# A change to a kernel

A Trainium2 kernel in raw Bass. Each change is traced through the code before it is run; then its result is given, and at the end why.

## The inputs

From the reference program:

~~~python
D_MODEL = 1024
BATCH = 1
SEQ = 512
DEPTH = 2
HEAD_DIM = 64
D_MIX = D_MODEL
D_FF = 2816
PLE_DIM = 256
ROPE_THETA = 10000.0
LN_EPS = 1e-5
RMS_EPS = 1e-6
NEG_INF = -1e30
LOG_FLOOR = 1e-30
ATTN_QBLK = 128
NSA_WIDTH = D_MIX // 4
NSA_HEADS = NSA_WIDTH // HEAD_DIM
NSA_KV = 1
CMP_LEN = 32
CMP_STRIDE = 16
CMP_HID = 256
SEL_BLOCK = 64
SEL_TOPN = 16
SEL_FORCE = 1e4
NSA_WINDOW = 512
NSA_QBLK = SEL_BLOCK
SWA_WIDTH = D_MIX // 4
SWA_HEADS = SWA_WIDTH // HEAD_DIM
SWA_KV = 2
SWA_WINDOW = 128
HGRN_WIDTH = D_MIX // 2
HGRN_HEADS = 4
HGRN_DIM = HGRN_WIDTH // HGRN_HEADS
HGRN_CHUNK = 64
N_IN = (NSA_WIDTH + 6 * NSA_KV * HEAD_DIM + 3 * NSA_HEADS
        + SWA_WIDTH + 2 * SWA_KV * HEAD_DIM + 4 * HGRN_WIDTH)
kernel_name = 'hybrid_nsa_swa_hgrn2_macaron_deepnorm'
_drawn_inputs = setup_inputs
def setup_inputs(seed: int = 0) -> dict:
    key = jax.random.key(seed)
    ks = jax.random.split(key, 20)
    f32 = jnp.float32
    beta = (8.0 * DEPTH) ** -0.25
    def nrm(k, shape, scale):
        return jax.random.normal(k, shape, f32) * scale
    return {
        'x': nrm(ks[0], (BATCH, SEQ, D_MODEL), 1.0),
        'p': nrm(ks[1], (DEPTH, BATCH, SEQ, PLE_DIM), 1.0),
        'ln_g': 1.0 + nrm(ks[2], (DEPTH, 3, D_MODEL), 0.02),
        'ln_b': nrm(ks[3], (DEPTH, 3, D_MODEL), 0.02),
        'ffn_w_gu': nrm(ks[4], (DEPTH, 2, D_MODEL, 2 * D_FF), D_MODEL ** -0.5),
        'ffn_w_down': nrm(ks[5], (DEPTH, 2, D_FF, D_MODEL), beta * D_FF ** -0.5),
        'w_in': nrm(ks[6], (DEPTH, D_MODEL, N_IN), D_MODEL ** -0.5),
        'w_out': nrm(ks[7], (DEPTH, D_MIX, D_MODEL), beta * D_MIX ** -0.5),
        'cmp_pos': nrm(ks[8], (DEPTH, CMP_LEN, HEAD_DIM), 0.1),
        'cmp_k_w1': nrm(ks[9], (DEPTH, CMP_LEN * HEAD_DIM, CMP_HID), (CMP_LEN * HEAD_DIM) ** -0.5),
        'cmp_k_w2': nrm(ks[10], (DEPTH, CMP_HID, HEAD_DIM), CMP_HID ** -0.5),
        'cmp_v_w1': nrm(ks[11], (DEPTH, CMP_LEN * HEAD_DIM, CMP_HID), (CMP_LEN * HEAD_DIM) ** -0.5),
        'cmp_v_w2': nrm(ks[12], (DEPTH, CMP_HID, HEAD_DIM), CMP_HID ** -0.5),
        'swa_sinks': nrm(ks[13], (DEPTH, SWA_HEADS), 0.5),
        'hgrn_lb_raw': nrm(ks[14], (DEPTH, HGRN_WIDTH), 0.1),
        'hgrn_norm_g': 1.0 + nrm(ks[15], (DEPTH, HGRN_WIDTH), 0.02),
        'ple_w': nrm(ks[16], (DEPTH, PLE_DIM, D_MODEL), beta * PLE_DIM ** -0.5),
        'ple_gate_w': nrm(ks[17], (DEPTH, D_MODEL, D_MODEL), D_MODEL ** -0.5),
        'ple_gate_b': nrm(ks[18], (DEPTH, D_MODEL), 0.02),
    }
def setup_inputs(seed=0):
    import zlib
    import numpy as np
    out = dict(_drawn_inputs(seed))
    spreads = {}
    factors = {'cmp_pos': 7.947,
     'cmp_k_w1': 4.628,
     'cmp_k_w2': 4.836,
     'swa_sinks': 8.0,
     'hgrn_lb_raw': 4.548,
     'hgrn_norm_g': 8.0,
     'ple_gate_b': 8.0}
    for name, (base, spread) in spreads.items():
        noise = np.random.default_rng([zlib.crc32(name.encode()), seed]).standard_normal(out[name].shape)
        drawn = base * np.exp(spread * noise) if base else spread * noise
        out[name] = __import__('jax').numpy.asarray(drawn.astype(out[name].dtype))
    for name, factor in factors.items():
        out[name] = (out[name] * factor).astype(out[name].dtype)
    return out
~~~

## The kernel

This version passes the check below. Parts that the changes do not touch are left out, as marked.

~~~python
from contextlib import ExitStack
import numpy as np
import concourse.bass as bass
from concourse import mybir
F32 = mybir.dt.float32
F32R = mybir.dt.float32r
BF16 = mybir.dt.bfloat16
ALU = mybir.AluOpType
ACT = mybir.ActivationFunctionType
AX = mybir.AxisListType
P = 128
D_MODEL, SEQ, DEPTH, D_FF, PLE_DIM = 1024, 512, 2, 2816, 256
HEAD_DIM, NSA_HEADS, SWA_HEADS, HGRN_HEADS = 64, 4, 4, 4
CMP_LEN, CMP_STRIDE, CMP_HID = 32, 16, 256
N_CMP = (SEQ - CMP_LEN) // CMP_STRIDE + 1
DT = D_MODEL // P
FT = D_FF // P
QT = SEQ // P
PT_ = PLE_DIM // P
KT = DT
# ... lines 21 to 27 left out
RAW, SPLIT = 3, 4
SBUF_BEGIN, SBUF_END = 16512, 229344
LEVELS, FINE = 7, 4
T_Q, T_CMP, T_KK, T_VV, T_GATE, T_SQ, T_SK, T_SV, T_HQ, T_HF, T_HI, T_HG = 0, 2, 3, 4, 5, 6, 8, 9, 10, 14, 18, 22
# ... lines 32 to 63 left out
def build(nc, x, p, ln_g, ln_b, ffn_w_gu, ffn_w_down, w_in, w_out, cmp_pos, cmp_k_w1, cmp_k_w2, cmp_v_w1,
          cmp_v_w2, swa_sinks, hgrn_lb_raw, hgrn_norm_g, ple_w, ple_gate_w, ple_gate_b, consts_d, rope_d, out):
    with ExitStack() as whole:
        def place(at, name, shape, dt=F32):
            tile = nc.alloc_sbuf_tensor_at(name, shape, dt, offset=at[0])
            at[0] += (2 if dt == BF16 else 4) * int(np.prod(shape[1:]))
            at[0] += -at[0] % 32
            assert at[0] <= SBUF_END
            return tile
        ps = whole.enter_context(nc.psum_tensor("banks", [P, 8, 512], F32))
# ... lines 74 to 84 left out
        whi = place(low, "w_hi", [P, SPLIT, KT, P], F32R)
        wlo = place(low, "w_lo", [P, SPLIT, KT, P], F32R)
        STAGE_END = high[0]
        xhi = place(high, "xhi", [P, DT, SEQ], F32R)
        xT = place(high, "xT", [P, DT, SEQ])
        par = place(high, "par", [P, P])
        xsum = place(high, "xsum", [P, SEQ])
        shift = place(high, "shift", [P, SEQ])
        xlo = place(high, "xlo", [P, DT, SEQ], F32R)
# ... lines 94 to 100 stand in the diff
                "misc_in": 16 * 3, "aux_in": 16 * 3, "rope_in": 16 * 2, "made": 4, "out_act": 16, "out_dve": 10,
                "a0": 4, "d0": 4, "a1": 4, "d1": 4, "d2": 4, "negated": 4, "lev_exp": 8, "a2": 4, "d3": 4, "c_mm": 16, "att_done": 16,
                "b4_mm": 17, "b4_out": 17, "st_mm": 12, "st_out": 12, "att_mm": 4, "pv_done": 16, "o_raw": 4, "sq_done": 4, "ms_mm": 4,
                "ms_out": 4, "rs_act": 4, "o_done": 4, "pos_turned": 1, "pos_out": 1, "blk_zero": 1, "blk_done": 2,
                "rope_swap": 24, "rope_step": 6, "rope_out": 6, "swapped": 4,
                "sv_turned": 1, "sv_out": 1, "gate_turned": 1, "gates_raw": 1, "gates_in": 1, "hg_gated": 4, "hg_hi": 4, "hg_lo": 4,
# ... lines 107 to 110 left out
        sems = {name: nc.alloc_semaphore(name) for name in SIZE}
# ... lines 112 to 115 left out
        def upto(name, i, n):
            size = SIZE[name]
            if isinstance(size, int):
                return sems[name], size * i + n
            return sems[name], (i // len(size)) * sum(size) + sum(size[:i % len(size)]) + n
        steps = {"dve": 0, "act": 0}
        def then(eng, which, ins):
            ins.then_inc(sems[f"{which}_step"], 1)
            steps[which] += 1
            eng.wait_ge(sems[f"{which}_step"], steps[which])
        def piece_of(w, layer, k0, kt, c0, n=P):
            return w[layer].rearrange("(t p) n -> p t n", p=P)[:, k0:k0 + kt, c0:c0 + n]
        stream, split_at, first_of, cmp_at = [], [], {}, {}
        def add(src, kt, n=P, split=True, cmp=None):
# ... lines 130 to 134 left out
        for layer in range(DEPTH):
# ... lines 136 to 172 left out
        def load_piece(sp, c):
            src, kt, n, _n, of_cmp = stream[c]
            if c >= RAW:
                _s, _k, _w, before, cmp = stream[c - RAW]
                if cmp is None:
                    sp.wait_ge(sems["lo_done"], before + 1)
# ... lines 179 to 197 left out
        def split_hi(act, n):
# ... lines 199 to 202 left out
            if n >= SPLIT:
                act.wait_ge(sems["mm_done"], n - SPLIT + 1)
            act.activation(part_view(whi, n), raw_view(c).rearrange("p k n -> p (k n)"), ACT.Copy).then_inc(sems["hi_done"], 1)
        def split_lo(dve, n):
# ... lines 207 to 209 left out
            dve.tensor_tensor(part_view(wlo, n), raw_view(split_at[n]).rearrange("p k n -> p (k n)"), part_view(whi, n),
                              ALU.subtract).then_inc(sems["lo_done"], 1)
        def ahead(s):
            return (4, 5) if s == 3 else (6, 7) if s == 4 else (s + 3,)
        def three(pe, bank, w_hi, w_lo, x_hi, x_lo, first, last):
            pe.matmul(bank, w_hi, x_hi, start=first, stop=False)
            pe.matmul(bank, w_hi, x_lo, start=False, stop=False)
            return pe.matmul(bank, w_lo, x_hi, start=False, stop=last)
        def multiply(pe, n, bank, hi, lo, first=True, last=True, ks=None, ready=None, finish=True):
            kt = stream[split_at[n]][1]
            ks = range(kt) if ks is None else ks
            pe.wait_ge(sems["lo_done"], n + 1)
            slot = n % SPLIT
            for i, k in enumerate(ks):
                if ready:
                    ready(k)
                mm = three(pe, ps[:, bank, :], whi[:, slot, k, :], wlo[:, slot, k, :], hi(k), lo(k),
# ... lines 227 to 232 stand in the diff
            for k in range(DT + 1):
                if k < DT:
                    pe.wait_ge(*upto("x_hi", layer, k + 1))
                    for u in range(3):
                        slot = (n + u) % SPLIT
                        pe.matmul(ps[:, banks[u], :], whi[:, slot, k, :], xhi[:, k, :], start=(k == 0), stop=False)
                        pe.matmul(ps[:, banks[u], :], wlo[:, slot, k, :], xhi[:, k, :], start=False, stop=False)
                if k:
                    pe.wait_ge(*upto("x_lo", layer, k))
                    for u in range(3):
                        slot = (n + u) % SPLIT
                        mm = pe.matmul(ps[:, banks[u], :], whi[:, slot, k - 1, :], xlo[:, k - 1, :], start=False, stop=(k == DT))
                        if k == DT:
                            mm.then_inc(sems["mm_done"], 1)
        HALVES = (slice(0, SEQ // 2), slice(SEQ // 2, SEQ))
        def multiply_halves(pe, n, banks, i, behind=None):
            for h, cols in enumerate(HALVES):
                x_hi, x_lo = ("x_hi_a", "x_hi_b")[h], ("x_lo_a", "x_lo_b")[h]
                for k in range(DT + 1):
                    if k < DT:
                        pe.wait_ge(*upto(x_hi, i, k + 1))
                        for u in range(3):
                            if h == 0 and k == 0:
                                pe.wait_ge(sems["lo_done"], n + u + 1)
# ... lines 257 to 259 left out
                    if k:
                        pe.wait_ge(*upto(x_lo, i, k))
                        for u in range(3):
                            slot = (n + u) % SPLIT
                            mm = pe.matmul(ps[:, banks[u], cols], whi[:, slot, k - 1, :], xlo[:, k - 1, cols], start=False, stop=(k == DT))
                            if h == 1 and k == DT:
                                mm.then_inc(sems["mm_done"], 1)
# ... lines 267 to 292 left out
        def tile_act(act, i, h, j):
            layer, which, cols = i // 3, i % 3, HALVES[h]
            scaled, x_hi, affine = (("scaled_a", "x_hi_a", "affine_a"), ("scaled_b", "x_hi_b", "affine_b"))[h]
# ... lines 296 to 315 left out
            dve.tensor_tensor(xT[:, j, cols], xT[:, j, cols], ps[:, (6, 7)[h], cols], ALU.subtract).then_inc(sems["dve_step"], 1)
# ... lines 317 to 320 left out
            dve.wait_ge(sems["dve_step"], centred)
            dve.tensor_tensor(xT[:, j, cols], xT[:, j, cols], xsum[:, cols], ALU.mult).then_inc(sems[("scaled_a", "scaled_b")[h]], 1)
        def low_dve(dve, i, h, j):
            cols = HALVES[h]
            affine, x_hi, x_lo = (("affine_a", "x_hi_a", "x_lo_a"), ("affine_b", "x_hi_b", "x_lo_b"))[h]
# ... lines 326 to 372 left out
        UP = 2 * FT
        def ffn_of(layer, half):
            return 2 * layer + half, 3 * layer + 2 * half, first_of["ffn", layer, half]
        def ffn_pe(pe, layer, half):
# ... lines 377 to 383 left out
            last = n0 + UP + 3 * (DT - 1)
# ... lines 385 to 396 left out
            for j in range(DT - 1):
                for part, (k0, kt) in enumerate(DOWN):
# ... lines 399 to 404 left out
                    multiply(pe, n0 + UP + 3 * j + part, 4 + j % 2, lambda k: hhi[:, k0 + k, :], lambda k: hlo[:, k0 + k, :],
                             first=(part == 0), last=(part == 2), ready=ready if j == 0 and part == 2 else None)
# ... lines 407 to 417 left out
                pe.wait_ge(sems["lo_done"], last + part + 1)
# ... lines 419 to 425 left out
            mm.then_inc(sems["half_mm"], 1)
# ... lines 427 to 432 left out
            last_tile(0, 4, b_, range(3, DT)).then_inc(sems["mm_done"], 1)
            last_tile(1, 4, b_, range(DT)).then_inc(sems["mm_done"], 1)
            pe.wait_ge(*upto("v_out", i, 1))
            pe.matmul(ps[:, 7, b_], mean_w[:], xsum[:, b_], start=True, stop=False)
            last_tile(2, 4, b_, range(DOWN[2][1])).then_inc(sems["mm_done"], 1)
# ... lines 438 to 450 left out
                act.wait_ge(sems["mm_done"], n0 + 2 * q + 1)
# ... lines 452 to 487 left out
                act.activation(sq_f[(DT - 1) % 2][:, HALVES[h]], xT[:, DT - 1, HALVES[h]], ACT.Square).then_inc(sems["sq_half"], 1)
# ... lines 489 to 513 left out
                dve.wait_ge(sems["mm_done"], n0 + 2 * q + 2)
# ... lines 515 to 521 left out
                dve.wait_ge(sems["mm_done"], n0 + UP + 3 * j + 3)
# ... lines 523 to 559 left out
                    dve.wait_ge(sems["mm_done"], following)
                cols = HALVES[h]
                dve.tensor_tensor(xT[:, j, cols], xT[:, j, cols], ps[:, (5, 4)[h], cols], ALU.add).then_inc(sems["y_half"], 1)
# ... lines 563 to 600 left out
        E_BANK, G_BANK, TURN_BANK = (0, 1, 2, 6, 7, 0, 3, 4), (3, 4, 5, 3, 4, 5, 6, 7), (0, 1, 2, 5)
        def embed_pe(pe, layer, at_, tiles):
            n, whole_ = first_of["ple", layer] + at_, PLE_ORDER[at_]
            pe.wait_ge(sems["lo_done"], n + 1)
# ... lines 605 to 607 left out
            for j in tiles:
                if j == 5:
                    pe.wait_ge(*upto("e_done", layer, 1))
# ... lines 611 to 616 left out
            if tiles[-1] == whole_[-1]:
                mm.then_inc(sems["mm_done"], 1)
        def turn_out(pe, layer, tiles):
            for j in tiles:
                pe.wait_ge(*upto("e_done", layer, max(j + 1, 6)))
# ... lines 622 to 625 left out
                mm.then_inc(sems["turned"], 1)
        def ple_pe(pe, layer):
            n0 = first_of["ple", layer]
# ... lines 629 to 634 stand in the diff
                if (h, k) == (0, DT):
                    pe.wait_ge(*upto("v_out", 3 * layer + 2, 2))
                    embed_pe(pe, layer, 0, (2,))
            multiply_halves(pe, n0 + 1, (3, 4, 5), 3 * layer + 2, behind)
            embed_pe(pe, layer, 4, (3, 4, 5))
            gates_of(5, 3, 1)
            gates_of(6, 4, 2)
            gates_of(7, 5, 3)
# ... lines 643 to 649 stand in the diff
                turn_out(pe, layer, (4, 5, 6))
                turn_last(pe, layer, 1)
        LAST_BANK, LAST_TURN = (7, 6), (5, 7)
        def last_gate(pe, layer):
            n = first_of["ple", layer] + 10
            slot = n % SPLIT
            pe.wait_ge(sems["lo_done"], n + 1)
            for h, cols in enumerate(HALVES):
                pe.wait_ge(*(upto("e_act", layer, 7) if h else upto("e_done", layer, 5)))
                for k in range(DT):
                    mm = three(pe, ps[:, LAST_BANK[h], cols], whi[:, slot, k, :], wlo[:, slot, k, :], xhi[:, k, cols], xlo[:, k, cols],
# ... lines 661 to 663 left out
                mm.then_inc(sems["mm_done" if h else "gate_half"], 1)
        def turn_last(pe, layer, h):
            pe.wait_ge(*upto("e_done", layer, DT + h))
# ... lines 667 to 671 left out
        def ple_act(act, layer):
            n0 = first_of["ple", layer]
            piece = (1, 2, 3, 5, 6, 7, 9, 10)
            def sigm(j):
                act.wait_ge(sems["mm_done"], n0 + piece[j] + 1)
                if j >= 2:
                    act.wait_ge(*upto("e_done", layer, j - 1))
# ... lines 679 to 685 stand in the diff
                sigm(j)
                split_hi(act, n0 + 5 + j)
# ... lines 688 to 690 left out
                split_hi(act, n0 + 6 + j)
            split_hi(act, n0 + 12)
# ... lines 693 to 702 stand in the diff
                for j in range(4):
                    out_tile(act, j)
                for h, cols in enumerate(HALVES):
                    if h:
                        act.wait_ge(sems["mm_done"], n0 + 11)
                    else:
                        act.wait_ge(sems["gate_half"], 1)
                        act.wait_ge(*upto("e_done", layer, 6))
                    act.activation(gate[:, 1, cols], ps[:, LAST_BANK[h], cols], ACT.Tanh, scale=0.5,
                                   bias=gbh[:, DT * layer + 7:DT * layer + 8]).then_inc(sems["e_act"], 1)
# ... lines 713 to 716 left out
        def ple_dve(dve, layer):
            n0 = first_of["ple", layer]
            def combine(j):
# ... lines 720 to 722 left out
                dve.scalar_tensor_tensor(out=xT[:, j, :], in0=prod[:, j % 2, :], scalar=0.5, in1=xT[:, j, :],
                                         op0=ALU.mult, op1=ALU.add).then_inc(sems["e_done"], 1)
            def x_lower(j):
                dve.wait_ge(*upto("x_hi", layer + 1, j + 1))
                dve.tensor_tensor(xlo[:, j, :], xT[:, j, :], xhi[:, j, :], ALU.subtract).then_inc(sems["x_lo"], 1)
# ... lines 728 to 733 left out
                split_lo(dve, n0 + 6 + j)
            split_lo(dve, n0 + 12)
# ... lines 736 to 745 stand in the diff
                for h, cols in enumerate(HALVES):
                    dve.wait_ge(*upto("e_act", layer, DT + h))
                    then(dve, "dve", dve.scalar_tensor_tensor(out=prod[:, 1, cols], in0=gate[:, 1, cols], scalar=1.0,
                                                              in1=ps[:, E_BANK[7], cols], op0=ALU.add, op1=ALU.mult))
                    dve.scalar_tensor_tensor(out=xT[:, 7, cols], in0=prod[:, 1, cols], scalar=0.5, in1=xT[:, 7, cols],
                                             op0=ALU.mult, op1=ALU.add).then_inc(sems["e_done"], 1)
# ... lines 752 to 756 left out
        at_m = [low[0]]
        proj = place(at_m, "proj", [P, 22, SEQ])
# ... lines 759 to 768 left out
        att = place(at_m, "att", [P, 2, P])
        kd_t = place(at_m, "kd_t", [P, P])
        state = place(at_m, "state", [P, 2, P])
        dec = place(at_m, "dec", [P, 2, QT])
        pos_t = place(at_m, "pos_t", [P, CMP_LEN])
        w2k = place(at_m, "w2k", [P, 2, P])
        w2v = place(at_m, "w2v", [P, 2, HEAD_DIM])
        hid = place(at_m, "hid", [P, 2, 32])
        kc = place(at_m, "kc", [P, 2, NC])
        UN = NSA_HEADS * QT
# ... lines 779 to 789 stand in the diff
        rope_t = (karg, logf)
        prob = [lev[:, 4:6, :], lev[:, 6:8, :], lev[:, 2:4, :]]
# ... lines 792 to 798 left out
        H, STEPS, FIRST_STEP, N_IN = HGRN_HEADS, HGRN_HEADS * QT, 7, 26
        ROPE_STEPS, LATE = (18, 19, 20, 22, 23, 24), FIRST_STEP + STEPS
        ROPE = ((T_SQ, T_SQ), (T_SQ + 1, T_SQ + 1), (T_SK, T_SK), (T_Q, T_HQ + 1), (T_Q + 1, T_HF + 1), (T_KK, T_KK))
        T_SK_SWAP, T_KK_SWAP = T_HQ + 2, T_HF + 2
# ... lines 803 to 812 left out
        def chunk_bank(s):
            return s if s < 4 else s % 2
# ... lines 815 to 866 left out
        def in_pe(pe, layer):
# ... lines 868 to 902 left out
            def products(n):
# ... lines 904 to 911 left out
                else:
                    pe.wait_ge(*upto("b4_out", layer, 4 * H))
# ... lines 914 to 943 left out
            for s in range(3, N_IN):
# ... lines 945 to 948 left out
                if s == N_IN - 1:
# ... lines 950 to 953 left out
                    for e in range(3, 6):
                        eighth(pe, layer, e)
# ... lines 956 to 962 stand in the diff
                    pe.transpose(ps[:, 7, 0:CMP_LEN], pos2, ident[0:CMP_LEN, 0:CMP_LEN]).then_inc(sems["pos_turned"], 1)
                if n == -1:
# ... lines 965 to 967 left out
                for h in range(H - 1):
# ... lines 969 to 972 left out
                if s == LATE + 1:
                    pe.wait_ge(*upto("o_raw", layer, H))
# ... lines 975 to 978 left out
        def in_act(act, layer):
            i, n0 = mix_of(layer)
            def out(s):
                act.wait_ge(sems["mm_done"], n0 + s + 1)
# ... lines 983 to 985 left out
                act.activation(chunk_tile(s), ps[:, chunk_bank(s), :], ACT.Silu if gate_ else ACT.Copy).then_inc(sems["out_act"], 1)
            def part(h, k):
                if k == 0:
# ... lines 989 to 993 left out
                    act.activation(lsp[:], lsp[:], ACT.Ln, bias=1.0).then_inc(sems["a0"], 1)
                if k == 1:
# ... lines 996 to 999 left out
                    act.activation(lsg[:], lsg[:], ACT.Ln, bias=1.0).then_inc(sems["a1"], 1)
                if k == 2:
                    act.wait_ge(*upto("d2", layer, h + 1))
                    for l0, l1 in ((0, 4), (4, LEVELS)):
                        l2 = lev[:, LEVELS * (h % 2) + l0:LEVELS * (h % 2) + l1, :].rearrange("p l n -> p (l n)")
                        act.activation(l2, l2, ACT.Exp).then_inc(sems["lev_exp"], 1)
                    act.activation(kd_of(h), kd_of(h), ACT.Exp)
                    act.activation(dec[:, h % 2, :], cum[:, :].rearrange("p (c n) -> p c n", n=P)[:, :, P - 1], ACT.Exp)
                    act.activation(qd_of(h), cum[:], ACT.Exp).then_inc(sems["a2"], 1)
# ... lines 1009 to 1024 left out
            def other_half(r):
# ... lines 1026 to 1030 left out
                for b in range(4):
                    to, of = slice(32 * b, 32 * b + 32), slice(32 * (b ^ 1), 32 * (b ^ 1) + 32)
                    act.activation(rope_t[r % 2][to, :], proj[of, ROPE[r][0], :], ACT.Copy).then_inc(sems["rope_swap"], 1)
            out(0)
            out(2)
            for s in range(3, N_IN + 1):
# ... lines 1037 to 1060 left out
                for g in range(H):
                    if n == squares_step(g):
# ... lines 1063 to 1065 left out
                        act.activation(rms[:], proj[:, T_HI + g, :], ACT.Square).then_inc(sems["sq_done"], 1)
                    if n == squares_step(g) + 1 and g < 3:
                        root(act, layer, g)
                if s == LATE + 2:
                    act.wait_ge(*upto("sv_turned", layer, 1))
                    act.activation(v_tok[:, 1].rearrange("p c d -> p (c d)"), ps[:, 6, :], ACT.Copy).then_inc(sems["sv_out"], 1)
                if s in ROPE_STEPS:
                    other_half(ROPE_STEPS.index(s))
                for r, src, dst in ((2, T_SK, T_SK_SWAP), (5, T_KK, T_KK_SWAP)):
                    if s == ROPE_STEPS[r] + (1 if r == 5 else 3):
                        act.wait_ge(*upto("rope_out", layer, r + 1))
                        for hh in range(2):
                            act.activation(proj[half(1 - hh), dst, :], proj[half(hh), src, :], ACT.Copy).then_inc(sems["swapped"], 1)
                if s == N_IN - 1:
                    act.preload_act_table_set("natural_log_exp_and_others")
# ... lines 1081 to 1087 stand in the diff
            act.activation(rms[:], rms[:], ACT.Exp, scale=-0.5).then_inc(sems["rs_act"], 1)
        def in_dve(dve, layer):
            i, n0 = mix_of(layer)
            def out(s):
                dve.wait_ge(sems["mm_done"], n0 + s + 1)
                dve.tensor_copy(chunk_tile(s), ps[:, chunk_bank(s), :]).then_inc(sems["out_dve"], 1)
            def part(h, k):
                z = proj[:, T_HF + h, :]
# ... lines 1096 to 1102 left out
                if k == 1:
# ... lines 1104 to 1109 left out
                    dve.scalar_tensor_tensor(out=karg, in0=karg, scalar=one_m, in1=cum,
                                             op0=ALU.add, op1=ALU.subtract).then_inc(sems["d1"], 1)
                if k == 2:
# ... lines 1113 to 1118 left out
                    last = cum.rearrange("p (c n) -> p c n", n=P)[:, :, P - 1:P].broadcast_to([P, QT, P])
                    dve.tensor_tensor(kd_of(h).rearrange("p (c n) -> p c n", n=P), last,
                                      karg.rearrange("p (c n) -> p c n", n=P), ALU.add).then_inc(sems["d2"], 1)
                if k == 3:
# ... lines 1123 to 1129 left out
                    dve.tensor_tensor(qd_of(h), qd_of(h), proj[:, T_HQ + h, :], ALU.mult).then_inc(sems["d3"], 1)
# ... lines 1131 to 1180 left out
            for s in range(3, N_IN + 1):
# ... lines 1182 to 1205 left out
                for g in range(H):
                    if n == QT * g + QT:
                        dve.wait_ge(*upto("pv_done", layer, n))
                        dve.tensor_copy(proj[:, T_HI + g, :], ps[:, 6, :]).then_inc(sems["o_raw"], 1)
                    if n == squares_step(g) + 1:
                        dve.wait_ge(*upto("ms_mm", layer, g + 1))
                        dve.tensor_scalar(var[:], ps[:, 7, :], float(D_MODEL // P), RMS_EPS, ALU.mult, ALU.add).then_inc(sems["ms_out"], 1)
# ... lines 1213 to 1221 left out
                    gated(dve, layer, 1)
                if s == LATE + 2:
# ... lines 1224 to 1230 stand in the diff
            then(dve, "dve", dve.tensor_tensor(var[:], var[:], rms[:], ALU.mult))
            then(dve, "dve", dve.scalar_tensor_tensor(out=var[:], in0=var[:], scalar=-0.5, in1=rms[:], op0=ALU.mult, op1=ALU.mult))
            then(dve, "dve", dve.scalar_tensor_tensor(out=var[:], in0=var[:], scalar=1.5, in1=rms[:], op0=ALU.add, op1=ALU.mult))
            dve.scalar_tensor_tensor(out=o, in0=var[:], scalar=par[:, PNG + H * layer + g:PNG + H * layer + g + 1], in1=o,
                                     op0=ALU.mult, op1=ALU.mult).then_inc(sems["o_done"], 1)
        def open_gates(dve, layer):
            dve.wait_ge(*upto("gates_in", layer, 1))
            then(dve, "dve", dve.tensor_scalar(gates[:], gates[:], 0.5, 0.5, ALU.mult, ALU.add))
            then(dve, "dve", dve.tensor_scalar(anyv[:], c_mat(C_CMP, 1), -1.0, None, ALU.is_ge))
            g0 = gates[:, 0, :].rearrange("p (h b) -> p b h", b=3)[:, 0]
            then(dve, "dve", dve.tensor_scalar(g0, g0, anyv[:, 0:1], None, ALU.mult))
        def gated(dve, layer, h):
            dve.wait_ge(*chunk_out(layer, ORDER.index(T_HG + h)))
            dve.wait_ge(*upto("o_done", layer, h + 1))
            dve.tensor_tensor(proj[:, T_HI + h, :], proj[:, T_HI + h, :], gate_of(h), ALU.mult).then_inc(sems["hg_gated"], 1)
# ... lines 1246 to 1258 left out
        def mix_sp(sp, state, layer):
# ... lines 1260 to 1263 left out
            for hh in range(2):
                sp.dma_start(pos2[:, half(hh)], cmp_pos[layer]).then_inc(sems["misc_in"], 16)
            load_until(sp, state, split_at[n0 + 12])
            for hh in range(2):
                sp.dma_start(w2k[:, :, half(hh)], cmp_k_w2[layer].rearrange("(t p) n -> p t n", p=P)).then_inc(sems["aux_in"], 16)
            sp.dma_start(w2v[:], cmp_v_w2[layer].rearrange("(t p) n -> p t n", p=P)).then_inc(sems["aux_in"], 16)
            load_until(sp, state, split_at[n0 + 22])
            sp.wait_ge(*upto("d1", layer, H))
            sp.wait_ge(*upto("a1", layer, H))
            sp.dma_start(cos[:], rope_d[:, 0:SEQ]).then_inc(sems["rope_in"], 16)
            sp.dma_start(sin[:], rope_d[:, SEQ:2 * SEQ]).then_inc(sems["rope_in"], 16)
            load_until(sp, state, split_at[n0 + N_IN + DT + KH - 1] + 1)
        SWA, SLC, WIN = range(3)
# ... lines 1277 to 1282 left out
        KH = DT // 2
        ATT_BANK = (2, 3, 0, 1, 4, 5, 2, 3)
# ... lines 1285 to 1292 stand in the diff
            kind, g, i, k0 = units[n]
            return (i + 1 - k0) * P
        def c_mat(c, n=P):
            return mask_b[:, c - C_MASK:c - C_MASK + n]
        def turned_both(n):
            return ps[:, 4, :].rearrange("p (h n) -> p h n", h=2)[:, :, 0:width(n)]
# ... lines 1299 to 1307 left out
        def scores(pe, layer, n):
# ... lines 1309 to 1311 left out
            if n == 2:
                pe.wait_ge(*chunk_out(layer, N_IN - 1))
                pe.wait_ge(*chunk_out(layer, N_IN - 2))
            if n == SWA_N:
                pe.wait_ge(*upto("swapped", layer, 4))
            w_, c0 = width(n), score_cols(n).start
            wm = w_ if kind == SWA else P
            for hh in range(2):
                qs = proj[half(hh), T_SQ + g if kind == SWA else (T_HQ + 1, T_HF + 1)[g], tokens(i)]
                if kind == SWA:
                    ks = T_SK if g == hh else T_SK_SWAP
                else:
                    ks = T_KK if kind - SLC == hh else T_KK_SWAP
                pe.matmul(ps[:, score_bank(n) + hh, c0:c0 + w_], qs, proj[half(hh), ks, k0 * P:(i + 1) * P], start=True, stop=False)
            for hh in range(2):
                mm = pe.matmul(ps[:, score_bank(n) + hh, c0 + w_ - wm:c0 + w_], ident_b[:, 0:P], c_mat(C_CAUSAL + P - wm, wm), start=False, stop=True)
            mm.then_inc(sems["s_ready"], 1)
# ... lines 1329 to 1335 stand in the diff
            if kind == SWA:
                two_sinks = sinks[:, SWA_HEADS * layer + 2 * g:SWA_HEADS * layer + 2 * g + 2]
                then(dve, "dve", dve.scalar_tensor_tensor(out=m2, in0=m2, scalar=SCALE, in1=two_sinks, op0=ALU.mult, op1=ALU.max))
                dve.tensor_tensor(es, two_sinks, m2, ALU.subtract)
                dve.tensor_scalar(nb2, m2, -1.0, None, ALU.mult).then_inc(sems["nb_ready"], 1)
            else:
                dve.tensor_scalar(nb2, m2, -SCALE, None, ALU.mult).then_inc(sems["nb_ready"], 1)
        def exponentials(act, layer, n):
            kind, w_ = units[n][0], width(n)
            act.wait_ge(*upto("nb_ready", layer, n + 1))
            if n == 1:
                act.wait_ge(*upto("c_mm", layer, STEPS))
# ... lines 1348 to 1357 stand in the diff
            pe.wait_ge(raw_in[one % RAW], arrived(one))
            for k in range(2):
# ... lines 1360 to 1363 left out
        def heads_pe(pe, layer):
            i_norm, n0 = mix_of(layer)
            w0 = n0 + N_IN
# ... lines 1367 to 1456 left out
                pe.wait_ge(sems["lo_done"], n + 1)
# ... lines 1458 to 1461 left out
                    mm.then_inc(sems["mm_done" if k0 else "att_mm"], 1)
# ... lines 1463 to 1465 left out
                pe.wait_ge(sems["lo_done"], n + 1)
# ... lines 1467 to 1469 left out
                mm.then_inc(sems["mm_done" if h else "half_mm"], 1)
# ... lines 1471 to 1527 left out
        def heads_act(act, layer):
            i_norm, n0 = mix_of(layer)
            w0 = n0 + N_IN
            def out_hi(g):
# ... lines 1532 to 1541 stand in the diff
                    act.activation(gates[:], src, ACT.Copy).then_inc(sems["gates_raw"], 1)
                if n == HID_ACT - 1:
                    act.preload_act_table_set("exp_and_others")
                    act.wait_ge(*upto("gates_raw", layer, 1))
                    act.activation(gates[:], gates[:], ACT.Tanh, scale=0.5).then_inc(sems["gates_in"], 1)
                if n == HID_ODD:
                    act.wait_ge(*upto("cmp_mm", layer, 8))
                    act.activation(hid_odd, ps[half(1), 5, 0:CMP_HID], ACT.Copy).then_inc(sems["hid_odd"], 1)
# ... lines 1550 to 1552 left out
                if n == HID_TURN:
# ... lines 1554 to 1556 left out
                    act.activation(hid_v, turned[:, :, 1:2, :].broadcast_to([P, 2, 4, 32]), ACT.Copy).then_inc(sems["hid_out"], 1)
                if n == KC_TURN:
# ... lines 1559 to 1561 left out
                    for s_ in range(2):
                        act.activation(kc[half(s_), s_, 0:N_CMP], ps[half(s_), 7, 0:N_CMP], ACT.Copy, scale=0.5).then_inc(sems["kc_out"], 1)
                    for q4 in range(4):
                        rows_ = slice(32 * q4, 32 * q4 + 32)
                        act.activation(vc[rows_, q4, :], ps[rows_, 7, P:P + HEAD_DIM], ACT.Copy, scale=0.5).then_inc(sems["kc_out"], 1)
                if n == SC_TURN + 1:
                    act.wait_ge(*upto("sc_sub", layer, 1))
                    act.activation(p_cmp, p_cmp, ACT.Exp, scale=SCALE).then_inc(sems["sc_exp"], 1)
                if n == PCT_TURN:
                    act.wait_ge(*upto("pct_ready", layer, 1))
                    act.activation(pt_cmp, ps[:, 7, :], ACT.Copy).then_inc(sems["pct_out"], 1)
                if n in SPLIT_TURNS:
                    split_hi(act, w0 + 1 + SPLIT_TURNS.index(n))
            for n in range(UNITS + 4):
                if 3 <= n < UNITS + 3:
# ... lines 1577 to 1581 left out
                    act.activation(prob_t[:, m % 3, :, 0:width(m)], src, ACT.Copy).then_inc(sems["ev_act"], 1)
# ... lines 1583 to 1593 left out
                act.activation(sq_m[j][:, HALVES[h]], xT[:, j, HALVES[h]], ACT.Square).then_inc(sems["sq_half"], 1)
# ... lines 1595 to 1618 left out
        def heads_dve(dve, layer):
            i_norm, n0 = mix_of(layer)
            w0 = n0 + N_IN
            def between(n):
# ... lines 1623 to 1627 left out
                if n == HID_DVE:
                    dve.wait_ge(*upto("hid_act", layer, 1))
                    dve.wait_ge(*upto("hid_sum", layer, 1))
                    dve.scalar_tensor_tensor(out=hid_t, in0=hid_t, scalar=1.0, in1=hid_odd,
                                             op0=ALU.add, op1=ALU.mult).then_inc(sems["hid_dve"], 1)
                if n == SC_TURN:
# ... lines 1634 to 1636 left out
                    dve.tensor_tensor(p_cmp, sc, st_cmp[:, 0, :, None].broadcast_to([P, UN, NC]), ALU.subtract).then_inc(sems["sc_sub"], 1)
            def weights_cmp():
                dve.wait_ge(*upto("sc_exp", layer, 1))
                then(dve, "dve", dve.tensor_reduce(st_cmp[:, 1, :], p_cmp[:, :, 0:N_CMP], AX.X, ALU.add))
                then(dve, "dve", dve.reciprocal(st_cmp[:, 2, :], st_cmp[:, 1, :]))
                for g in range(2):
                    gc = gates[:, :, :].rearrange("p i (h b) -> p b i h", b=3)[:, 0, :, 2 * g:2 * g + 2]
                    rc = st_cmp[:, 2, 2 * QT * g:2 * QT * (g + 1)].rearrange("p (i s) -> p i s", s=2)
                    then(dve, "dve", dve.tensor_tensor(rc, rc, gc, ALU.mult))
                dve.tensor_tensor(p_cmp, p_cmp, st_cmp[:, 2, :, None].broadcast_to([P, UN, NC]), ALU.mult).then_inc(sems["pc_done"], 1)
            def half_out(c):
                dve.wait_ge(sems["mm_done"], w0 + c + 1)
                dve.scalar_tensor_tensor(out=xT[:, c, :], in0=xT[:, c, :], scalar=ALPHA, in1=ps[:, 7, :],
# ... lines 1650 to 1681 stand in the diff
                    split_lo(dve, w0 + 1 + SPLIT_TURNS.index(n - 1))
                if 2 <= n <= UNITS:
                    normalise(n - 1)
# ... lines 1685 to 1687 left out
            def add(a, bank, sem):
                if a < KH:
                    dve.wait_ge(*upto("att_mm", layer, a + 1))
                else:
                    dve.wait_ge(sems["mm_done"], w0 + DT + a - KH + 1)
                dve.tensor_tensor(xT[:, a, :], xT[:, a, :], ps[:, bank, :], ALU.add).then_inc(sems[sem], 1)
            def less(a, sem):
                return dve.tensor_tensor(xT[:, a, :], xT[:, a, :], shift[:], ALU.subtract).then_inc(sems[sem], 1)
# ... lines 1696 to 1708 left out
                dve.wait_ge(sems["dve_step"], ready)
                add(a, ATT_BANK[a], "y_ok")
                ready = pre(a + 1)
            last = pre(7)
            def add_half(a, h, bank):
                if h:
                    dve.wait_ge(sems["mm_done"], w0 + DT + a - KH + 1)
                else:
                    dve.wait_ge(*upto("half_mm", i_norm, a - (DT - 2) + 1))
                cols = HALVES[h]
                dve.tensor_tensor(xT[:, a, cols], xT[:, a, cols], ps[:, bank, cols], ALU.add).then_inc(sems["y_half"], 1)
            dve.wait_ge(sems["dve_step"], last)
# ... lines 1721 to 1784 left out
            pe.wait_ge(sems["lo_done"], u + 1)
# ... lines 1786 to 1790 left out
                mm.then_inc(sems["mm_done"], 1)
# ... lines 1792 to 1813 left out
                act.activation(xhi[:, j, :], ps[:, X_BANK[j], :], ACT.Copy).then_inc(sems["x_hi"], 1)
# ... lines 1815 to 1845 left out
                dve.tensor_tensor(xlo[:, j, :], ps[:, X_BANK[j], :], xhi[:, j, :], ALU.subtract).then_inc(sems["x_lo"], 1)
# ... lines 1847 to 1957 left out
~~~

## The check

Each version is built for the chip and then run in the instruction-level simulator with its race detector on. The run must end, and the outputs must be finite and agree with the reference within bounds. A version can fail by a data race, a semaphore race, a deadlock, NaN or inf, wrong values, a read of memory that it has not written, or a refusal by the build. The simulator fills memory that was never written with NaN and refuses most reads of bytes that still belong to an earlier tile.

## Change 1, to the kernel above

~~~diff
--- before.py
+++ after.py
@@ -94,7 +94,7 @@
         PG, PB, PGB, PNG, PLB = 0, 24 * DEPTH, 48 * DEPTH, 56 * DEPTH, 60 * DEPTH
         SIZE = {"y_raw": (2, 4, 2), "y_ok": (DT - 1, DT - 2, DT - 1), "m0_mm": 1, "squared": (DT - 1, DT - 2, DT - 1), "sq_used": (DT - 1, 0, DT - 1), "pair_sum": 1, "acc": (DT - 4, DT - 5, DT - 4),
                 "mean_mm": 2, "sq_mm": 2, "d2_out": 2, "v_out": 2, "r_out": 2,
-                "x_hi": DT, "x_lo": DT, "half_mm": (1, 2, 1), "y_half": (2, 4, 2), "sq_half": (2, 4, 2), "scaled_a": DT, "affine_a": DT, "x_hi_a": DT, "x_lo_a": DT,
+                "x_hi": DT, "x_lo": DT, "x_read": DT - 1, "hg_free": 1, "half_mm": (1, 2, 1), "y_half": (2, 4, 2), "sq_half": (2, 4, 2), "scaled_a": DT, "affine_a": DT, "x_hi_a": DT, "x_lo_a": DT,
                 "scaled_b": DT, "affine_b": DT, "x_hi_b": DT, "x_lo_b": DT,
                 "gate_done": FT, "h_done": FT, "h_hi": FT, "h_lo": FT,
                 "p_in": 16 * QT, "p_turned": PT_, "p_hi": PT_, "p_lo": PT_, "e_act": (DT, DT + 1), "e_done": (DT, DT + 1),
@@ -227,6 +227,7 @@
                            first and i == 0, last and i == len(ks) - 1)
             if finish:
                 mm.then_inc(sems["mm_done"], 1)
+            return mm
         def multiply_first(pe, n, banks, layer):
             for u in range(3):
                 pe.wait_ge(sems["lo_done"], n + u + 1)
@@ -629,6 +630,14 @@
             def gates_of(at_, j, need):
                 pe.wait_ge(*upto("e_act" if j < 6 else "e_done", layer, need))
                 multiply(pe, n0 + at_, G_BANK[j], lambda k: xhi[:, k, :], lambda k: xlo[:, k, :])
+            def gates_read(at_, j, need):
+                n = n0 + at_
+                pe.wait_ge(*upto("e_done", layer, need))
+                pe.wait_ge(sems["lo_done"], n + 1)
+                for k in range(DT):
+                    mm = three(pe, ps[:, G_BANK[j], :], whi[:, n % SPLIT, k, :], wlo[:, n % SPLIT, k, :], xhi[:, k, :], xlo[:, k, :],
+                               k == 0, k == DT - 1)
+                    mm.then_inc(sems["mm_done" if k == DT - 1 else "x_read"], 1)
             def behind(h, k):
                 if (h, k) == (0, 1):
                     embed_pe(pe, layer, 0, (1,))
@@ -643,7 +652,7 @@
             embed_pe(pe, layer, 8, (6, 7))
             gates_of(9, 6, 4)
             if layer < DEPTH - 1:
-                gates_of(10, 7, 5)
+                gates_read(10, 7, 5)
             else:
                 turn_out(pe, layer, (0, 1, 2, 3))
                 last_gate(pe, layer)
@@ -679,7 +688,10 @@
                 act.activation(gate[:, j % 2, :], ps[:, G_BANK[j], :], ACT.Tanh, scale=0.5,
                                bias=gbh[:, DT * layer + j:DT * layer + j + 1]).then_inc(sems["e_act"], 1)
             def x_high(j):
-                act.wait_ge(sems["mm_done"], n0 + 11)
+                if j < DT - 1:
+                    act.wait_ge(*upto("x_read", layer, j + 1))
+                else:
+                    act.wait_ge(sems["mm_done"], n0 + 11)
                 act.wait_ge(*upto("e_done", layer, max(j + 1, 6)))
                 act.activation(xhi[:, j, :], xT[:, j, :], ACT.Copy).then_inc(sems["x_hi"], 1)
             for j in range(3):
@@ -693,10 +705,10 @@
             sigm(6)
             split_hi(act, n0 + 13)
             if layer < DEPTH - 1:
-                for j in range(3):
+                for j in range(6):
                     x_high(j)
                 sigm(7)
-                for j in range(3, DT):
+                for j in range(6, DT):
                     x_high(j)
                 split_hi(act, n0 + 14)
             else:
@@ -736,10 +748,10 @@
             combine(6)
             split_lo(dve, n0 + 13)
             if layer < DEPTH - 1:
-                for j in range(3):
+                for j in range(6):
                     x_lower(j)
                 combine(7)
-                for j in range(3, DT):
+                for j in range(6, DT):
                     x_lower(j)
                 split_lo(dve, n0 + 14)
             else:
@@ -779,11 +791,11 @@
         st_cmp = place(at_m, "st_cmp", [P, 3, UN])
         gates = place(at_m, "gates", [P, QT, 3 * NSA_HEADS])
         anyv = place(at_m, "anyv", [P, 1])
-        mx = place(at_m, "mx", [P, 2, 2])
-        nb = place(at_m, "nb", [P, 2, 2])
-        sums = place(at_m, "sums", [P, 2, 2])
-        rec = place(at_m, "rec", [P, 2, 2])
-        e_sink = place(at_m, "e_sink", [P, 2, 2])
+        mx = place(at_m, "mx", [P, 3, 2])
+        nb = place(at_m, "nb", [P, 3, 2])
+        sums = place(at_m, "sums", [P, 3, 2])
+        rec = place(at_m, "rec", [P, 3, 2])
+        e_sink = place(at_m, "e_sink", [P, 3, 2])
         assert at_m[0] <= STAGE_END
         var, rms, pos2 = xsum, shift, kd_t[0:CMP_LEN, :]
         cos, sin = lsp, lsg
@@ -956,7 +968,13 @@
                     square_mean(H - 1)
                 if s > 3:
                     pe.wait_ge(*chunk_out(layer, 2 if s == 4 else s - 2))
-                multiply(pe, n0 + s, chunk_bank(s), lambda k: xhi[:, k, :], lambda k: xlo[:, k, :])
+                x_parts = (lambda k: xhi[:, k, :], lambda k: xlo[:, k, :])
+                if s == N_IN - 1:
+                    mm = multiply(pe, n0 + s, chunk_bank(s), *x_parts, ks=range(KH, DT), last=False, finish=False)
+                    mm.then_inc(sems["hg_free"], 1)
+                    multiply(pe, n0 + s, chunk_bank(s), *x_parts, ks=range(KH), first=False)
+                else:
+                    multiply(pe, n0 + s, chunk_bank(s), *x_parts)
                 n = s - FIRST_STEP
                 if s == 4:
                     pe.wait_ge(*upto("misc_in", layer, 16 * 3))
@@ -1081,7 +1099,16 @@
                     root(act, layer, H - 1)
                     exponentials(act, layer, 0)
                     exponentials(act, layer, 1)
+                    for g in range(H - 1):
+                        head_hi(act, layer, g)
                     split_hi(act, n0 + N_IN)
+        def head_hi(act, layer, g):
+            act.wait_ge(*upto("hg_free", layer, 1))
+            act.wait_ge(*upto("hg_gated", layer, g + 1))
+            act.activation(xhi[:, 4 + g, :], proj[:, T_HI + g, :], ACT.Copy).then_inc(sems["hg_hi"], 1)
+        def head_lo(dve, layer, g):
+            dve.wait_ge(*upto("hg_hi", layer, g + 1))
+            dve.tensor_tensor(xlo[:, 4 + g, :], proj[:, T_HI + g, :], xhi[:, 4 + g, :], ALU.subtract).then_inc(sems["hg_lo"], 1)
         def root(act, layer, g):
             act.wait_ge(*upto("ms_out", layer, g + 1))
             then(act, "act", act.activation(rms[:], var[:], ACT.Ln))
@@ -1224,7 +1251,9 @@
                     gated(dve, layer, 2)
             scaled_head(dve, layer, H - 1)
             gated(dve, layer, H - 1)
+            head_lo(dve, layer, 0)
             split_lo(dve, n0 + N_IN)
+            head_lo(dve, layer, 1)
         def scaled_head(dve, layer, g):
             o = proj[:, T_HI + g, :]
             dve.wait_ge(*upto("rs_act", layer, g + 1))
@@ -1285,8 +1314,6 @@
         CMP_TURNS = {-1: (6, 7)}
         GATE_TURN = 1
         HID_ODD, HID_SUM, HID_ACT, HID_DVE, HID_TURN, KC_TURN, SC_TURN, PCT_TURN = 4, 5, 6, 7, 9, 10, 11, 14
-        HG_HI = {0: (0, 1), 1: (2, 3)}
-        HG_LO = {1: (0, 1), 2: (2, 3)}
         CHUNK_TURNS = (2, 4, 6, 7, 12, 15, 19, 22)
         SPLIT_TURNS = (2, 4, 5, 6, 13, 16, 19, 21, 24, 25, 26)
         def width(n):
@@ -1329,7 +1356,7 @@
         def row_max(dve, layer, n):
             kind, g, i, k0 = units[n]
             w_ = width(n)
-            m2, nb2, es = mx[:, n % 2, :], nb[:, n % 2, :], e_sink[:, n % 2, :]
+            m2, nb2, es = mx[:, n % 3, :], nb[:, n % 3, :], e_sink[:, n % 3, :]
             all_ = ps[:, score_bank(n):score_bank(n) + 2, score_cols(n)]
             dve.wait_ge(*upto("s_ready", layer, max(n + 1, 2)))
             then(dve, "dve", dve.tensor_reduce(m2, all_, AX.X, ALU.max))
@@ -1348,10 +1375,10 @@
             if n == 2:
                 act.wait_ge(*upto("hg_gated", layer, H))
             if kind == SWA:
-                act.activation(e_sink[:, n % 2, :], e_sink[:, n % 2, :], ACT.Exp)
+                act.activation(e_sink[:, n % 3, :], e_sink[:, n % 3, :], ACT.Exp)
             for hh in range(2):
                 e = act.activation(prob[n % 3][:, hh, 0:w_], ps[:, score_bank(n) + hh, score_cols(n)], ACT.Exp, scale=SCALE,
-                                   bias=nb[:, n % 2, hh:hh + 1], accum_out=sums[:, n % 2, hh:hh + 1])
+                                   bias=nb[:, n % 3, hh:hh + 1], accum_out=sums[:, n % 3, hh:hh + 1])
             e.then_inc(sems["exp_done"], 1)
         def eighth(pe, layer, e):
             one = cmp_at[layer, e]
@@ -1532,10 +1559,8 @@
                 act.wait_ge(*upto("v_done", layer, ENDS[g] + 1))
                 act.activation(xhi[:, GROUP_TILE[g], :], ps[:, 6, :], ACT.Copy).then_inc(sems["o_hi"], 1)
             def between(n):
-                for g in HG_HI.get(n, ()):
-                    act.wait_ge(sems["mm_done"], w0)
-                    act.wait_ge(*upto("hg_gated", layer, g + 1))
-                    act.activation(xhi[:, 4 + g, :], proj[:, T_HI + g, :], ACT.Copy).then_inc(sems["hg_hi"], 1)
+                if n == 0:
+                    head_hi(act, layer, H - 1)
                 if n == GATE_TURN:
                     act.wait_ge(*upto("gate_turned", layer, 1))
                     src = ps[:, 4, 0:P].rearrange("p (c d) -> p c d", d=32)[:, :, 0:3 * NSA_HEADS]
@@ -1650,32 +1675,31 @@
                                          op0=ALU.mult, op1=ALU.add).then_inc(sems["half_done"], 1)
             def normalise(n):
                 kind, g, i, k0 = units[n]
-                w_, s2, r2 = width(n), sums[:, n % 2, :], rec[:, n % 2, :]
+                w_, s2, r2 = width(n), sums[:, n % 3, :], rec[:, n % 3, :]
                 dve.wait_ge(*upto("exp_done", layer, n + 1))
                 if kind == SWA:
-                    then(dve, "dve", dve.tensor_tensor(s2, s2, e_sink[:, n % 2, :], ALU.add))
+                    then(dve, "dve", dve.tensor_tensor(s2, s2, e_sink[:, n % 3, :], ALU.add))
                 then(dve, "dve", dve.reciprocal(r2, s2))
                 if kind != SWA:
                     gk = gates[:, i, :].rearrange("p (h b) -> p b h", b=3)[:, kind, 2 * g:2 * g + 2]
                     then(dve, "dve", dve.tensor_tensor(r2, r2, gk, ALU.mult))
                 for hh in range(2):
                     p_ = prob[n % 3][:, hh, 0:w_]
-                    d = dve.tensor_scalar(p_, p_, rec[:, n % 2, hh:hh + 1], None, ALU.mult)
+                    d = dve.tensor_scalar(p_, p_, rec[:, n % 3, hh:hh + 1], None, ALU.mult)
                 d.then_inc(sems["p_norm"], 1)
             def out_lo(g):
                 dve.wait_ge(*upto("o_hi", layer, g + 1))
                 j = GROUP_TILE[g]
                 dve.tensor_tensor(xlo[:, j, :], ps[:, 6, :], xhi[:, j, :], ALU.subtract).then_inc(sems["o_lo"], 1)
             for n in range(UNITS + 4):
-                if n == 1:
-                    normalise(0)
                 if 1 < n < UNITS:
                     row_max(dve, layer, n)
                 if n == SC_TURN + 2:
                     weights_cmp()
-                for g in HG_LO.get(n, ()):
-                    dve.wait_ge(*upto("hg_hi", layer, g + 1))
-                    dve.tensor_tensor(xlo[:, 4 + g, :], proj[:, T_HI + g, :], xhi[:, 4 + g, :], ALU.subtract).then_inc(sems["hg_lo"], 1)
+                if n == 2:
+                    head_lo(dve, layer, 2)
+                    head_lo(dve, layer, 3)
+                    normalise(0)
                 if n - 1 in CHUNK_TURNS:
                     half_out(CHUNK_TURNS.index(n - 1))
                 if n - 1 in SPLIT_TURNS:
~~~

### Trace

1. The hunks, in order.
   - `SIZE`: adds `x_read` (7 per layer) and `hg_free` (1 per layer).
   - `multiply`: returns its last matmul.
   - `ple_pe`: `gates_read` replaces `gates_of(10, 7, 5)` when layer < DEPTH-1. It touches bank 7, xhi/xlo, `x_read` and `mm_done`.
   - `x_high`: tiles 0..6 wait on `x_read`, tile 7 on `mm_done`.
   - `ple_act` and `ple_dve`: six tiles, not three, come before `sigm(7)` and `combine(7)`.
   - `mx`, `nb`, `sums`, `rec`, `e_sink`: three slots, indexed `n % 3`.
   - `in_pe`: piece 25 runs k 4..7, then 0..3, with `hg_free` between.
   - `in_act`: heads 0..2 are split before `split_hi(act, n0 + N_IN)`. `head_hi` and `head_lo` are new.
   - `in_dve`: `head_lo` 0 and 1 stand around `split_lo`.
   - `HG_HI`, `HG_LO`: removed. Head 3's high part goes to `between(0)`.
   - `heads_dve`: `head_lo` 2 and 3, then `normalise(0)`, at n == 2.

2. Space. [P,2,2] in F32 is 16 bytes, rounded up to 32 by `at[0] += -at[0] % 32`. [P,3,2] is 24 bytes, also rounded to 32. The five tiles keep their footprint and every later offset stays. The two new semaphores go through `alloc_semaphore`. The skill overview gives 256 per core; the full list of names is partly left out, but the printed ones are far below that.

3. `gates_read`. It keeps the old waits: j = 7 made `gates_of` wait on `e_done` 5, and `multiply` waited on `lo_done` n+1. Start is at k 0 and stop at k 7, in bank `G_BANK[7]` = 7. Increments are k 0..6 to `x_read` (7, equal to `DT - 1`) and k 7 to `mm_done` (1). Only layer 0 runs it with DEPTH 2, so `upto("x_read", 0, j + 1)` is j+1. The increment sits on the third matmul of `three`, after the two that read xhi[k] and xlo[k]. The TensorE page of the Trainium skill says matmuls start and complete in program order, so count j+1 means tile j is fully read, by all earlier pieces too.

4. Can `x_high` and `x_lower` lock up? On ScalarE: sigm(6), split_hi(n0+13), x_high 0..5, sigm(7), x_high 6 and 7. Tiles 0..5 need `e_done` 6, which is combine(5), earlier on VectorE than combine(6). sigm(7) needs `mm_done` n0+11 and `e_done` 6, and PE reaches that count without any of these activations. Tile 6 needs `e_done` 7, given by combine(6), which stands before the lowers. combine(7) needs `e_act` 8 after x_lower(5), which needs `x_hi` 6, and that is issued before sigm(7). Tile 7 needs `e_done` 8 from combine(7). The chain descends and has no cycle. `x_lower` writes xlo[j] only after `x_hi`, hence after `x_read`.

5. Piece 25. First call: ks 4..7, first True, last False, so start falls on k 4 and no stop is given. Second call: ks 0..3, first False, stop on k 3. One start in bank 25 % 2 = 1, and no matmul is issued between the calls. All eight k are covered once, and `mm_done` rises once. `KH` = 4 is bound later in `build` than this definition, but `mix_sp` reads it the same way at call time. `hg_free` certifies that tiles 4..7 are read; `head_hi` writes only 4+g, within 4..7.

6. Does the removed `act.wait_ge(sems["mm_done"], w0)` guard anything else? Tiles 0..3 are still read by the second half of piece 25, and `out_hi` writes xhi[GROUP_TILE[g]]. It waits on `v_done` of a group end, a PE increment after piece 25 on an in-order array. `between` at later turns waits on `gate_turned` and `cmp_mm`, PE increments too. The hazard is closed by those lines.

7. The ScalarE block at s == N_IN - 1: root(3), exponentials 0 and 1, head_hi 0..2, split_hi(n0+26). It now needs `hg_free` and `hg_gated` 3.
   - PE's piece 25 needs chunk 23 out and `lo_done` n0+26, which belongs to piece n0+25, split before n0+26. It does not need the split now placed behind head_hi.
   - The square mean before piece 25 is already needed by root(3).
   - The eighths before it depend on raw loads whose stream order is left out.
   - `gated(dve, layer, 2)` stands at s == 25 on VectorE, before `scaled_head(H - 1)`. It waits on the chunk of T_HG+2. ORDER and the call of `out` in the ScalarE loop are left out; a cycle would need that chunk to be evacuated after this block. No printed line shows that.
   - head 3, whose gating follows the loop, is held back to `between(0)`, so the block never waits on it.

8. VectorE after the loop: scaled_head(3), gated(3), head_lo(0), split_lo, head_lo(1). `hg_hi` 1 and 2 come from the block, whose waits (`hg_gated` up to 3) precede these. `hg_lo` rises 1, 2, then 3, 4 at n == 2; `hg_hi` rises 1..3, then 4 in `between(0)`. Four each, equal to `SIZE`. xhi[4+g] is written once and then read by its lower part, in order.

9. Slots mod 3. With normalise(0) moved to n == 2, row_max(2) runs while unit 0 is unfinished. In two slots it would overwrite e_sink of unit 0; with 2 % 3 = 2 it does not. Units 0 and 1 hold slots 0 and 1. row_max(3) reuses slot 0: normalise(0) has waited `exp_done` 1, so nb 0 is read, and its e_sink read is behind a `then`. exponentials(3) writes sums 0 after `nb_ready` 4, which follows normalise(0). Middle trip n = 10: row_max(10) uses slot 1, last used by unit 7, normalised at n = 8. Last normalise comes at n = UNITS, unit UNITS-1. normalise(0), at n == 2 only, then normalise(1) keep `p_norm` in unit order.

10. Could delaying normalise(0) behind row_max(2) stall PE? That needs PE to want `p_norm` 1 before scores(2). The PE loop is left out. ScalarE evacuates under `if 3 <= n < UNITS + 3`, three turns behind, which fits a transposition of unit 0 no earlier than turn 2. head_lo 2 and 3 keep their old place after row_max(2), with no new blocker.

11. Weighing. No fault follows from a printed line. The riskiest new access is the early write of xhi[4+g] during piece 25, closed by `mm.then_inc(sems["hg_free"], 1)` after k 7 and the wait in `head_hi`. What remains is a deadlock through left-out ordering (T_HG+2's chunk, the eighths, scores(2)). The forecast is a pass.

Verdict before the run: it passes the check (chance of passing: 85 in 100).

### Result

The version passed the check. It also gave the right result on a Trainium2 chip.

## Why change 1 passed

A near version failed with a data race:

~~~text
RaceCondition: Single-core race (core 0)
READ(e_sink_98) without proper synchronization with prior op WRITE(e_sink_98) which is DVE instruction #511, but this READ is only synchronized with DVE instructions through #510.
Prior Instruction I-17994 : DVE TensorTensor wait:S[dve_step]>=138 out=[dt.float32@e_sink_98_set:[[4, 128], [1, 2]]] in=[dt.float32@sinks_55_set:[[8, 128], [1, 2]], dt.float32@mx_94_set:[[4, 128], [1, 2]]] op=AluOpType.subtract 
Current Instruction I-18001 : DVE TensorTensor wait:S[exp_done]>=1 out=[dt.float32@sums_96_set:[[4, 128], [1, 2]]] in=[dt.float32@sums_96_set:[[4, 128], [1, 2]], dt.float32@e_sink_98_set:[[4, 128], [1, 2]]] op=AluOpType.add  update:S[dve_step]++1
~~~

From that version to this one (the hunks that bear on the fault; one other is left out):

~~~diff
--- before.py
+++ after.py
@@ -792,9 +792,9 @@
         gates = place(at_m, "gates", [P, QT, 3 * NSA_HEADS])
         anyv = place(at_m, "anyv", [P, 1])
-        mx = place(at_m, "mx", [P, 2, 2])
-        nb = place(at_m, "nb", [P, 2, 2])
-        sums = place(at_m, "sums", [P, 2, 2])
-        rec = place(at_m, "rec", [P, 2, 2])
-        e_sink = place(at_m, "e_sink", [P, 2, 2])
+        mx = place(at_m, "mx", [P, 3, 2])
+        nb = place(at_m, "nb", [P, 3, 2])
+        sums = place(at_m, "sums", [P, 3, 2])
+        rec = place(at_m, "rec", [P, 3, 2])
+        e_sink = place(at_m, "e_sink", [P, 3, 2])
         assert at_m[0] <= STAGE_END
         var, rms, pos2 = xsum, shift, kd_t[0:CMP_LEN, :]
@@ -1357,5 +1357,5 @@
             kind, g, i, k0 = units[n]
             w_ = width(n)
-            m2, nb2, es = mx[:, n % 2, :], nb[:, n % 2, :], e_sink[:, n % 2, :]
+            m2, nb2, es = mx[:, n % 3, :], nb[:, n % 3, :], e_sink[:, n % 3, :]
             all_ = ps[:, score_bank(n):score_bank(n) + 2, score_cols(n)]
             dve.wait_ge(*upto("s_ready", layer, max(n + 1, 2)))
@@ -1376,8 +1376,8 @@
                 act.wait_ge(*upto("hg_gated", layer, H))
             if kind == SWA:
-                act.activation(e_sink[:, n % 2, :], e_sink[:, n % 2, :], ACT.Exp)
+                act.activation(e_sink[:, n % 3, :], e_sink[:, n % 3, :], ACT.Exp)
             for hh in range(2):
                 e = act.activation(prob[n % 3][:, hh, 0:w_], ps[:, score_bank(n) + hh, score_cols(n)], ACT.Exp, scale=SCALE,
-                                   bias=nb[:, n % 2, hh:hh + 1], accum_out=sums[:, n % 2, hh:hh + 1])
+                                   bias=nb[:, n % 3, hh:hh + 1], accum_out=sums[:, n % 3, hh:hh + 1])
             e.then_inc(sems["exp_done"], 1)
         def eighth(pe, layer, e):
@@ -1676,8 +1676,8 @@
             def normalise(n):
                 kind, g, i, k0 = units[n]
-                w_, s2, r2 = width(n), sums[:, n % 2, :], rec[:, n % 2, :]
+                w_, s2, r2 = width(n), sums[:, n % 3, :], rec[:, n % 3, :]
                 dve.wait_ge(*upto("exp_done", layer, n + 1))
                 if kind == SWA:
-                    then(dve, "dve", dve.tensor_tensor(s2, s2, e_sink[:, n % 2, :], ALU.add))
+                    then(dve, "dve", dve.tensor_tensor(s2, s2, e_sink[:, n % 3, :], ALU.add))
                 then(dve, "dve", dve.reciprocal(r2, s2))
                 if kind != SWA:
~~~

The tightest place is the delayed `normalise(0)`. At n == 2 VectorE now runs `row_max(dve, layer, 2)` first, then the two `head_lo` calls, then `normalise(0)`, so units 0, 1 and 2 are alive together.

`e_sink[:, n % 3, :]` keeps this right: unit 2 takes slot 2 and unit 0 keeps slot 0. Slot 0 comes back with `row_max` of unit 3 at n == 3. By then `normalise(0)` has passed `exp_done` 1, and its `then` has covered the `e_sink` read. The next write of `sums` slot 0, in `exponentials` of unit 3, waits for `nb_ready` 4, which comes later still.

In the near version `n % 2` puts unit 2 in slot 0. The message names the pair. I-17994, `ALU.subtract` in `row_max`, writes `e_sink` as #511 without a `then`. I-18001, the `ALU.add` in `normalise`, waits only for `exp_done` >= 1 and reads it, synchronized through #510. By the code, even an ordered read would find unit 2's value, and `exponentials` of unit 2 could overwrite `sums` slot 0 (not run).

The deciding rule comes from message and code: a per-unit buffer needs as many slots as there are units whose value in it is still to be read. The Vector page adds that program order alone does not make a same-engine read-after-write safe.

The trace in hindsight. Step 9 decided it: it named the overwrite of unit 0's `e_sink` by `row_max(2)` and closed it with 2 % 3 = 2, the very fault of the near version. Its middle trip recounts correctly: 10 % 3 = 7 % 3 = 1, and unit 7 is normalised at n = 8.

Several steps leaned on left-out lines, among them step 2 for the rest of the semaphore names, step 6 for who increments `v_done`, step 7 for `ORDER` and the eighths, step 10 for the PE loop. The passing run settles their doubts for the simulator: no deadlock or race arose there. The separate chip run gave the right result.

To carry over. When a consumer is moved behind the producer of a later unit, count the units then alive and check that every per-unit buffer whose value the moved consumer still has to read, small statistics included, has that many slots under the same index in writer and reader.
